# A change to a kernel

A Trainium2 kernel in Tile for eight cores. Each change is traced through the code before it is run; then its result is given, and at the end why.

## The inputs

From the reference program:

~~~python
D_MODEL = 1024
BATCH = 1
SEQ = 512
DEPTH = 1
CHUNK = 64
RET_HEADS = 8
RET_QK_DIM = 64
RET_V_DIM = 128
DSA_HEADS = 8
DSA_HEAD_DIM = 64
DSA_KV_LATENT = 128
IDX_HEADS = 8
IDX_DIM = 64
IDX_TOPK = 256
Q_BLOCK = 128
N_BUCKETS = 32
MAX_DISTANCE = 128
N_GROUPS = 4
EXPERTS_PER_GROUP = 4
N_EXPERTS = N_GROUPS * EXPERTS_PER_GROUP
EXPERT_FF = 256
EXPERT_TOPK = 2
MOE_BLOCK = 4096
ROPE_BASE = 10000.0
NORM_EPS = 1e-6
GN_EPS = 1e-5
IN_SPLITS = (RET_HEADS * RET_QK_DIM, RET_HEADS * RET_QK_DIM, RET_HEADS * RET_V_DIM, RET_HEADS * RET_V_DIM,
             DSA_HEADS * DSA_HEAD_DIM, DSA_KV_LATENT, IDX_HEADS * IDX_DIM, IDX_DIM, IDX_HEADS)
D_IN = sum(IN_SPLITS)
kernel_name = "chunk_causal_retention_dsa_hmoe_block"
_drawn_inputs = setup_float32
def setup_float32(seed: int = 0) -> dict:
    key = jax.random.key(0)
    ks = jax.random.split(key, 24)
    f = jnp.float32
    L, D = DEPTH, D_MODEL
    RV = RET_HEADS * RET_V_DIM
    DV = DSA_HEADS * DSA_HEAD_DIM
    def nrm(k, shape, scale):
        return jax.random.normal(k, shape, f) * scale
    def gain(k, shape):
        return 1.0 + 0.05 * jax.random.normal(k, shape, f)
    return {
        "x": nrm(ks[0], (BATCH, SEQ, D), 1.0),
        "c": nrm(ks[1], (BATCH, D), 1.0),
        "w_ada": nrm(ks[2], (L, D, 6 * D), 0.5 * D ** -0.5),
        "b_ada": nrm(ks[3], (L, 6 * D), 0.01),
        "norm_mix_g": gain(ks[4], (L, D)),
        "w_in": nrm(ks[5], (L, D, D_IN), D ** -0.5),
        "ret_gn_g": gain(ks[6], (L, RV)),
        "dsa_kv_norm_g": gain(ks[7], (L, DSA_KV_LATENT)),
        "w_dsa_kv_up": nrm(ks[8], (L, DSA_KV_LATENT, 2 * DSA_HEAD_DIM), DSA_KV_LATENT ** -0.5),
        "rel_bias": nrm(ks[9], (N_BUCKETS, DSA_HEADS), 0.5),
        "w_ret_out": nrm(ks[10], (L, RV, D), RV ** -0.5),
        "w_dsa_out": nrm(ks[11], (L, DV, D), DV ** -0.5),
        "w_gate": nrm(ks[12], (L, D, 2 * D), D ** -0.5),
        "b_gate": nrm(ks[13], (L, 2 * D), 0.01),
        "w_o": nrm(ks[14], (L, D, D), D ** -0.5),
        "norm_ffn_g": gain(ks[15], (L, D)),
        "w_group_router": nrm(ks[16], (L, D, N_GROUPS), D ** -0.5),
        "b_group_router": nrm(ks[17], (L, N_GROUPS), 0.01),
        "w_expert_router": nrm(ks[18], (L, D, N_EXPERTS), D ** -0.5),
        "b_expert_router": nrm(ks[19], (L, N_EXPERTS), 0.01),
        "w_exp_gate": nrm(ks[20], (L, N_EXPERTS, D, EXPERT_FF), D ** -0.5),
        "w_exp_up": nrm(ks[21], (L, N_EXPERTS, D, EXPERT_FF), D ** -0.5),
        "w_exp_down": nrm(ks[22], (L, N_EXPERTS, EXPERT_FF, D), EXPERT_FF ** -0.5),
        "norm_final_g": gain(ks[23], (D,)),
    }
def setup_float32(seed=0):
    import zlib
    import numpy as np
    out = dict(_drawn_inputs(seed))
    spreads = {}
    factors = {'b_ada': 4.94,
     'norm_mix_g': 3.725,
     'ret_gn_g': 8.0,
     'dsa_kv_norm_g': 8.0,
     'rel_bias': 4.734,
     'b_gate': 8.0,
     'norm_ffn_g': 3.402,
     'b_group_router': 8.0,
     'b_expert_router': 35.953}
    for name, (base, spread) in spreads.items():
        noise = np.random.default_rng([zlib.crc32(name.encode()), seed]).standard_normal(out[name].shape)
        drawn = base * np.exp(spread * noise) if base else spread * noise
        out[name] = __import__('jax').numpy.asarray(drawn.astype(out[name].dtype))
    for name, factor in factors.items():
        out[name] = (out[name] * factor).astype(out[name].dtype)
    return out
def setup_inputs():
    return {k: jnp.asarray(v).astype(jnp.bfloat16) for k, v in setup_float32(0).items()}
~~~

## The kernel

This version passes the check below. Parts that the changes do not touch are left out, as marked.

~~~python
import math
import ml_dtypes
import numpy as np
import concourse.bass as bass
from concourse import mybir
AF = mybir.ActivationFunctionType
ALU = mybir.AluOpType
AX = mybir.AxisListType
BF = mybir.dt.bfloat16
F16 = mybir.dt.float16
F32 = mybir.dt.float32
I16 = mybir.dt.int16
ALL = [list(range(8))]
RING = ("core_a", "core_b", "hbm")
NEG = -30000.0
NBIAS = 584
ROUNDS = 4
LEVELS = 5 ** ROUNDS
def input_shard_spec():
    return {
        "c": (None, RING),
        "w_ada": (None, RING, None),
        "w_gate": (None, None, RING),
        "b_gate": (None, RING),
        "ret_gn_g": (None, RING),
        "w_exp_gate": (None, RING, None, None),
        "w_exp_up": (None, RING, None, None),
        "w_exp_down": (None, RING, None, None),
    }
def _rel_bucket(rel):
    n = np.abs(rel)
    nf = np.maximum(n, 1).astype(np.float32)
    large = 8 + (np.log(nf / np.float32(8)) / np.float32(math.log(128 / 8)) * np.float32(8)).astype(np.int32)
    large = np.minimum(large, 15)
    return (rel > 0).astype(np.int32) * 16 + np.where(n < 8, n, large)
def _tables():
    t = {}
    t["ident"] = np.eye(128)
    E = np.zeros((64, 132))
# ... lines 40 to 42 left out
    for par in range(2):
# ... lines 44 to 56 left out
    for par in range(2):
# ... lines 58 to 72 left out
    cos, sin = np.tile(np.cos(ang), (2, 1)), np.tile(np.sin(ang), (2, 1))
# ... lines 74 to 82 left out
    t["iota"] = np.tile(np.arange(8), (128, 1))
# ... lines 84 to 117 left out
SHARE = dict(
    rl="C8", wa2="C8", w2="C8", ys="D8", wvgg="D8", wa1="G4", hfg="I4", wA="E20", wo="E20", wdo="B8",
    P="G4", hid="G4", sl="H4", PT="I4", hb="I4", sd="H4",
    hf="f2a", u32="f2a", mixa="f2a", hgf="f2b", xn="f2b", mixb="f2b", t1="f2a", t2x="f2b", hot="hg", ysum0="f2a", ysB="f2b", ysA1="f2c", ysA2="f2d", xg="f2c", u2l="f2d", junk="f2c", vf="f2c", vm="f2d", xoT="f2g", Ef="f2e", gb="f2e",
)
def kernel(tc, ins, outs):
    nc = tc.nc
    V, S, G, T, SP = nc.vector, nc.scalar, nc.gpsimd, nc.tensor, nc.sync
# ... lines 126 to 133 left out
    scr = nc.dram_tensor("bias_scr", [8, NBIAS], BF)
# ... lines 135 to 140 left out
    with ExitStack() as es:
        sb = es.enter_context(tc.sbuf_pool(name="sb", bufs=1))
        pp = es.enter_context(tc.psum_pool(name="pp", bufs=4))
        def st(shape, dt, name):
            return sb.tile(shape, dt, name=name, tag=SHARE.get(name, name))
        def ps(shape, name, dt=F32, tag="ps"):
            return pp.tile(shape, dt, name=name, tag=tag)
# ... lines 148 to 152 left out
        uo = st([128, 2, 8, 64], F16, "uo"); uG = st([128, 8, 8, 64], F16, "uG")
# ... lines 154 to 156 left out
        UPC = ((0, 2), (2, 5), (5, 8))
        u2 = [st([128, b - a, 64], BF, f"u2{i}") for i, (a, b) in enumerate(UPC)]; ug = [st([128, 8, b - a, 64], BF, f"ug{i}") for i, (a, b) in enumerate(UPC)]
        gT = st([16, 64], F16, "gT"); gTg = st([16, 8, 64], F16, "gTg")
        PCS = ((0, 4), (4, 6), (6, 7), (7, 8))
        yr = [st([128, 8, b - a, 64], BF, f"yr{i}") for i, (a, b) in enumerate(PCS)]
        os_ = st([64, 1024], BF, "os_"); w13 = st([128, 2, 2, 8, 256], BF, "w13")
        og = w13[0:64].rearrange("p a b k f -> p (a b k f)").rearrange("p (r d) -> p r d", r=8)
        cc = es.enter_context(tc.collective(
            replica_groups=ALL,
            shared_outs=[t[:] for t in (m1g, m2g, ikg, lag, uG, rt_r, dq_r, gt_r, *ug, rbg, gTg, *yr)] + [og],
            sems=19))
        sems = list(cc.sems)
        def gather(dst, src, i):
            inc = cc.remote_dma_broadcast_einops(dst, src, remote_sem=sems[i], repeat="R p f -> S p R f")
            cc.wait_inc(sems[i], inc, acquire=[dst])
        def a2a(dst, src, i):
            inc = cc.remote_dma_broadcast_einops(dst, src, remote_sem=sems[i], rearrange="R p S f -> S p R f")
            cc.wait_inc(sems[i], inc, acquire=[dst])
        def gate(ap):
            G.memset(ap, 0.0)
        es.enter_context(tc.manual_schedule())
# ... lines 178 to 184 left out
        crow = st([1, 128], BF, "crow")
        SP.dma_start(crow[:], ins["c"][:, :])
        S.dma_start(identb[:], idb_d[:, :])
        for nm_, r0, n in (("b_ada", 32, 48), ("norm_mix_g", 8, 8), ("norm_ffn_g", 16, 8), ("b_gate", 80, 2), ("ret_gn_g", 82, 1), ("dsa_kv_norm_g", 83, 1)):
            G.dma_start(vrow[r0:r0 + n], ins[nm_].rearrange("l (r d) -> (l r) d", d=128))
        wa1 = st([128, 2048], BF, "wa1")
        for a, b in ((0, 768), (768, 1408), (1408, 2048)):
# ... lines 192 to 195 left out
        wA = st([128, 8, 712], BF, "wA")
        wdkv, wiq, wik, wiw = wA[:, :, 0:128], wA[:, :, 128:640], wA[:, :, 640:704], wA[:, :, 704:712]
        for k in range(8):
            SP.dma_start(wA[:, k], win[:, k, 3584:4296])
# ... lines 200 to 203 left out
        SP.dma_start(blob[:, :nc2], blob_d[:, :nc2])
        def C(nm_):
            a, n = cols[nm_]
            return blob[:, a:a + n]
        coef = st([128, 2 * ROUNDS], F32, "coef")
        SP.dma_start(coef[:], coef_d[:, :])
        relb = st([32, 8], BF, "relb")
        SP.dma_start(relb[:], ins["rel_bias"][:, :])
        hot = st([32, NBIAS], BF, "hot")
        SP.dma_start(hot[:], hot_d[bass.ds(pid, 1)].rearrange("o b m -> b (o m)"))
        wkv = st([128, 128], BF, "wkv")
        SP.dma_start(wkv[:], ins["w_dsa_kv_up"].rearrange("l p d -> p (l d)"))
        wqk = st([128, 8, 2, 64], BF, "wqk")
        wdh = st([128, 8, 2, 64], BF, "wdh")
        SP.dma_start(wdh[:, :, 0], win[:, :, 3072:3584].rearrange("p k (c d) -> p k c d", c=8)[:, :, bass.ds(pid, 1), :].rearrange("p k o d -> p k (o d)"))
        for s in range(2):
            SP.dma_start(wqk[:, :, s], win[:, :, s * 512:(s + 1) * 512].rearrange("p k (c d) -> p k c d", c=8)[:, :, bass.ds(pid, 1), :].rearrange("p k o d -> p k (o d)"))
        iqbd = st([128, 4, 2, 4, 16], F16, "iqbd")
        dqbd = st([128, 4, 2, 4, 16], F16, "dqbd")
        wsel = [st([128, 4, 4, 2, 16], F16, f"wsel{a}") for a in range(2)]
# ... lines 224 to 233 left out
        V.memset(lo[:], 0.0)
        def heat(n):
            wps = ps([128, 256], "wps", tag="lg")
            for _ in range(n):
                T.matmul(wps[:], warm[:, 0:128], warm[:], start=True, stop=True)
        heat(5)
        cps = ps([128, 1], "cps")
        T.matmul(cps[:], crow[:], oneb[:], start=True, stop=True)
        heat(4)
        cth = st([128, 1], F32, "cth"); scT = st([128, 2], F16, "scT"); scF = st([128, 1], F32, "scF"); cT = st([128, 1], F32, "cT")
        S.activation(cth[:], cps[:], AF.Tanh, scale=0.5)
        V.tensor_scalar(cT[:], cps[:], 0.5, None, op0=ALU.mult)
        V.scalar_tensor_tensor(scF[:], cth[:], 1.0, cT[:], op0=ALU.add, op1=ALU.mult)
        V.tensor_copy(scT[:, 0:1], scF[:])
        V.tensor_tensor(scT[:, 1:2], scF[:], scT[:, 0:1], op=ALU.subtract)
        mps = ps([128, 16, 2], "mps")
        for m in range(16):
# ... lines 251 to 258 left out
        G.tensor_tensor(rstd[:], msx[:], mhalf[0:64, 0:1], op=ALU.pow)
        heat(3)
        xop = ps([128, 8, 64], "xop", BF)
        for k in range(8):
            T.transpose(xop[:, k], xo[:, k * 128:(k + 1) * 128], identb[0:64, 0:64])
        vps = ps([128, 96], "vps", BF)
        T.transpose(vps[:], vrow[:], identb[0:96, 0:96])
        heat(3)
        wikw = st([128, 8, 2, 64], BF, "wikw")
        G.tensor_copy(wikw[:, 0:4], wik[:, 0:4].unsqueeze(2).to_broadcast([128, 4, 2, 64]))
        identf = st([128, 128], F32, "identf")
        S.copy(identf[:], identb[:])
        xoT = st([128, 8, 64], F32, "xoT")
        S.copy(xoT[:], xop[:])
        vT = st([128, 96], F32, "vT")
        V.tensor_copy(vT[:], vps[:])
        ident = st([128, 128], F16, "ident")
        S.copy(ident[:], identb[:])
        dg = st([64, 64], F32, "dg")
        V.tensor_scalar(dg[:], identf[0:64, 0:64], rstd[:], None, op0=ALU.mult)
        rb = ps([128, 64], "rb")
        T.matmul(rb[:], onesf[0:64, :], dg[:], start=True, stop=True)
        heat(13)
        mod1 = st([128, 2, 8], F32, "mod1")
        V.tensor_reduce(mod1[:].rearrange("p s k -> p (s k)"), m1g[:].rearrange("p r m -> p m r"), axis=AX.X, op=ALU.add)
# ... lines 284 to 288 left out
        for a in (1, 0):
            ks = slice(4 * a, 4 * a + 4)
            V.tensor_tensor(xn[:, ks], xoT[:, ks], rb[:].unsqueeze(1).to_broadcast([128, 4, 64]), op=ALU.mult)
        ka, kb, kc = slice(0, 4), slice(4, 6), slice(6, 8)
        for eng, ks, n in ((G, kc, 2), (V, ka, 4)):
            eng.tensor_tensor(u32[:, ks], xn[:, ks], gs1[:, ks].unsqueeze(2).to_broadcast([128, n, 64]), op=ALU.mult)
            eng.tensor_tensor(u32[:, ks], u32[:, ks], mod1[:, 0, ks].unsqueeze(2).to_broadcast([128, n, 64]), op=ALU.add)
        for k in (4, 5):
            S.activation(u32[:, k], xn[:, k], AF.Identity, scale=gs1[:, k:k + 1], bias=mod1[:, 0, k:k + 1])
        V.tensor_copy(wikw[:, 4:8], wik[:, 4:8].unsqueeze(2).to_broadcast([128, 4, 2, 64]))
        for ks in (kb, ka, kc):
            S.copy(uo[:, 0, ks], u32[:, ks])
        for eng, ks in ((V, kb), (V, ka), (G, kc)):
            eng.tensor_tensor(uo[:, 1, ks], u32[:, ks], uo[:, 0, ks], op=ALU.subtract)
        ikp = ps([128, 64], "ikp")
        ikord = [(0, k) for k in (4, 5, 0, 1, 2, 3, 6, 7)] + [(1, k) for k in (4, 5, 0, 1, 2, 3, 6, 7)]
        for j, (a, k) in enumerate(ikord):
            T.matmul(ikp[:], wikw[:, k].rearrange("p a b -> p (a b)"), uo[:, a, k], start=(j == 0), stop=(j == 15))
        S.copy(ikx[:, 0], ikp[:])
        V.tensor_tensor(ikx[:, 1], ikp[:], ikx[:, 0], op=ALU.subtract)
        gather(ikg[:].rearrange("p r a q -> p r (a q)"), ikx[:].rearrange("p a q -> p (a q)"), 1)
        gather(uG[:].rearrange("p r k q -> p r (k q)"), uo[:, 0].rearrange("p k q -> p (k q)"), 2)
        gate(blob[0:1, nc2:nc2 + 2])
        def loadw(dst, src, nk, wid):
            for k in range(nk):
                for c in range(0, wid, 512):
                    SP.dma_start(dst[:, k, c:c + 512], src[:, k, c:c + 512])
        ikf = [ikg[:, :, a].rearrange("p c (j i) -> p j c i", j=8) for a in range(2)]
        iwp = ps([64, 8], "iwp")
        for a in range(2):
            for k in range(8):
                T.matmul(iwp[:], uo[:, a, k], wiw[:, k], start=(a == 0 and k == 0), stop=(a == 1 and k == 7))
        iw = st([64, 4, 8], F32, "iw")
        V.tensor_tensor(iw[:], iwp[:].unsqueeze(1).to_broadcast([64, 4, 8]), Ef[:, 128:132].unsqueeze(2).to_broadcast([64, 4, 8]), op=ALU.mult)
        def wx_chain():
            wx = ps([128, 4, 8], "wx")
            T.matmul(wx[:].rearrange("p a b -> p (a b)"), Ef[:, 0:128], iw[:].rearrange("p a b -> p (a b)"), start=True, stop=True)
            wxm = st([128, 3, 8], F32, "wxm"); wcol = st([128, 3], F32, "wcol"); wch = st([128, 3], F16, "wch"); wcl = st([128, 3], F32, "wcl")
            V.tensor_tensor(wxm[:], wx[:, 1:4], C("hm").unsqueeze(1).to_broadcast([128, 3, 8]), op=ALU.mult)
            V.tensor_reduce(wcol[:], wxm[:], axis=AX.X, op=ALU.add)
            V.tensor_copy(wch[:], wcol[:])
            G.tensor_tensor(wcl[:], wcol[:], wch[:], op=ALU.subtract)
            for eng, a, wc in ((V, 0, wcol), (G, 1, wcl)):
                for t in range(1, 4):
                    eng.tensor_scalar(wsel[a][:, t, t], C("hq").unsqueeze(1).to_broadcast([128, 2, 16]), wc[:, t - 1:t], None, op0=ALU.mult)
        for m in range(4):
            if m % 2 == 0:
                qp = ps([128, 2, 4, 16], f"iqp{m}")
            for a in range(2):
                for k in range(8):
                    T.matmul(qp[:, m % 2].rearrange("p a b -> p (a b)"), wiq[:, k, m * 128:(m + 1) * 128], uo[:, a, k], start=(a == 0 and k == 0), stop=(a == 1 and k == 7))
            if m % 2:
                for par in range(2):
                    pr = slice(par * 64, par * 64 + 64)
                    S.copy(iqbd[pr, :, par, m - 1:m + 1], qp[pr].rearrange("p m t q -> p t m q"))
                if m == 1:
                    wx_chain()
                for par in range(2):
                    pr = slice(par * 64, par * 64 + 64)
                    qv = qp[pr].rearrange("p m t q -> p t m q")
                    V.tensor_tensor(iqbd[64 - par * 64:128 - par * 64, :, par, m - 1:m + 1], qv, iqbd[pr, :, par, m - 1:m + 1], op=ALU.subtract)
        ups = []
        for a, b in ((0, 512), (512, NBIAS)):
            up = ps([8, b - a], f"up{a}", tag="lg")
            T.matmul(up[:], relb[:], hot[:, a:b], start=True, stop=True)
            ups.append(up)
        ubs = st([8, NBIAS], BF, "ubs")
        S.copy(ubs[:, 0:512], ups[0][:])
        S.copy(ubs[:, 512:], ups[1][:])
        wvgg = st([128, 8, 4, 128], BF, "wvgg")
        wvg = wvgg[:, :, 0:2]
        wg = wvgg[:, :, 2:4].rearrange("p k a b -> p k (a b)")
        SP.dma_start(blob[:, nc2:], blob_d[:, nc2:])
        for s in range(2):
            for k in range(0, 8, 2):
                SP.dma_start(wvg[:, k:k + 2, s], win[:, k:k + 2, 1024 + s * 1024:2048 + s * 1024].rearrange("p k (c d) -> p k c d", c=8)[:, :, bass.ds(pid, 1), :].rearrange("p k o d -> p k (o d)"))
            if not s:
                cs = st([128, 1156], F16, "cs")
                SP.dma_start(cs[:], cs_d[bass.ds(pid, 1)].rearrange("o p f -> p (o f)"))
                gam = st([128, 4], F32, "gam")
                SP.dma_start(scr[:, :], ubs[:])
        for a, b in ((0, 2), (2, 4), (4, 6), (6, 8)):
            SP.dma_start(wg[:, a:b], ins["w_gate"].rearrange("l (k p) d -> p (l k) d", p=128)[:, a:b])
        ush = st([128, 512], BF, "ush")
        sv = scr[:, :]
        for jj in range(2):
            SP.dma_start(ush[64 * jj:64 * jj + 64], bass.AP(tensor=sv.tensor, offset=64 * jj, ap=[[1, 8], [NBIAS, 8], [1, 512]]))
        rl = st([128, 2, 4, 512], F16, "rl")
        scp = ps([128, 512], "scp")
        def spm(t):
            W = 128 * (t + 1)
            sp_ = ps([128, W], f"sp{t}", tag="lg")
            for a in range(2):
                T.matmul(sp_[:], iqbd[:, t].rearrange("p a b c -> p (a b c)"), ikf[a][:, 0:2 * (t + 1)], start=(a == 0), stop=(a == 1))
            S.activation(rl[:, 0, t, :W], sp_[:], AF.Relu)
            V.scalar_tensor_tensor(rl[:, 1, t, :W], sp_[:], 0.0, rl[:, 0, t, :W], op0=ALU.max, op1=ALU.subtract)
        def scm(t, a, b):
            W = 128 * (t + 1)
            T.matmul(scp[:, :W], wsel[a][:, t].rearrange("p a b c -> p (a b c)"), rl[:, b, t, :W], start=(t == 3 and a + b == 0), stop=(t == 1 and b == 1))
        for t in (3, 2, 1):
            spm(t)
# ... lines 390 to 395 left out
        for k in range(8):
            T.matmul(kvp[:], uo[:, 0, k], wdkv[:, k], start=(k == 0), stop=(k == 7))
        kss = st([64, 1], F32, "kss"); kms = st([64, 1], F32, "kms"); krs = st([64, 1], F32, "krs"); jk2 = st([64, 128], BF, "jk2")
        S.activation(jk2[:], kvp[:], AF.Square, accum_out=kss[:])
# ... lines 400 to 405 left out
        V.tensor_reduce(mx[:], scp[:], axis=AX.X, op=ALU.max)
        V.tensor_tensor(rng[:], mx[:], mn[:], op=ALU.subtract)
        V.tensor_scalar(rng[:], rng[:], 1.001, 1e-25, op0=ALU.mult, op1=ALU.max)
        V.reciprocal(rsc[:], rng[:])
        V.scalar_tensor_tensor(mn[:], rng[:], -1e-3, mn[:], op0=ALU.mult, op1=ALU.add)
        vf = st([128, 512], F32, "vf")
        V.scalar_tensor_tensor(vf[:], scp[:], mn[:], C("adm"), op0=ALU.subtract, op1=ALU.mult)
        vi = st([128, 512], I16, "vi")
        V.tensor_scalar(vi[:], vf[:], rsc[:], float(LEVELS - 1), op0=ALU.mult, op1=ALU.mult)
# ... lines 415 to 420 left out
        for r in range(ROUNDS):
# ... lines 422 to 429 left out
            if r < ROUNDS - 1:
                V.scalar_tensor_tensor(t2[:], own[:].to_broadcast([128, 2]), hstep, An[:], op0=ALU.mult, op1=ALU.add)
            V.scalar_tensor_tensor(lo2[:], own[:], hstep, lo[:], op0=ALU.mult, op1=ALU.add)
            if r < ROUNDS - 1:
                V.scalar_tensor_tensor(thr[:], oth[:].to_broadcast([128, 2]), hstep, t2[:], op0=ALU.mult, op1=ALU.add)
            V.scalar_tensor_tensor(lo[:], oth[:], hstep, lo2[:], op0=ALU.mult, op1=ALU.add)
        chi = st([128, 2], F32, "chi"); t8 = st([128, 8], F32, "t8s"); j8 = st([128, 8], F32, "j8"); th = st([128, 1], F32, "th")
# ... lines 437 to 448 left out
        E = C("Em")
        def uk(k):
            return uG[:, :, k]
        bgh = st([128, 2], F32, "bgh")
# ... lines 453 to 456 left out
        wk2 = st([128, 2, 64], BF, "wk2")
        G.tensor_copy(wk2[:], wkv[:, 0:64].unsqueeze(1).to_broadcast([128, 2, 64]))
        qkp = ps([128, 512], "qkp", tag="lg")
        for k in range(8):
# ... lines 461 to 468 left out
        qkr = st([128, 512], F16, "qkr")
        S.copy(qkr[:].rearrange("p (j c i) -> p j c i", j=8, c=8), qkp[:].rearrange("p (c j i) -> p j c i", j=8, c=8))
        S.mul(dq_s[:].rearrange("p c q -> p (c q)"), dqp[:], 0.125)
        qc = st([128, 512], F16, "qc"); qs = st([128, 512], F16, "qs")
# ... lines 473 to 476 left out
        latT = st([128, 8, 8, 8], F16, "latT")
        S.copy(latT[:], lag[:].rearrange("p c (j i) -> p j c i", j=8))
        latf = latT[:].rearrange("p a b c -> p (a b c)")
        vp = ps([128, 512], "vp")
# ... lines 481 to 483 left out
        wret = st([128, 8, 1024], BF, "wret")
        loadw(wret, ins["w_ret_out"].rearrange("l (k p) d -> p (l k) d", p=128), 8, 1024)
        for a in range(0, 4096, 512):
            SP.dma_start(wa2[:, a:a + 512], wada[:, 2048 + a:2560 + a])
        wdo = st([128, 4, 1024], BF, "wdo")
        loadw(wdo, ins["w_dsa_out"].rearrange("l (k p) d -> p (l k) d", p=128), 4, 1024)
        wrt = st([128, 8, 20], BF, "wrt")
        wo = st([128, 8, 1024], BF, "wo")
        wov = ins["w_o"].rearrange("l (k p) d -> p (l k) d", p=128)
        loadw(wo, wov, 5, 1024)
        rvT = st([128, 512], F16, "rvT")
        S.copy(rvT[:].rearrange("p (j c i) -> p j c i", j=8, c=8), vp[:].rearrange("p (c j i) -> p j c i", j=8, c=8))
        dkp = ps([128, 512], "dkp")
        T.matmul(dkp[:], wk2[:].rearrange("p a b -> p (a b)"), latf, start=True, stop=True)
        dkT = st([128, 512], F16, "dkT")
        S.copy(dkT[:], dkp[:])
        dvp = ps([128, 4, 64], "dvp")
        for t in range(4):
            T.matmul(dvp[:, t], latf[:, t * 128:(t + 1) * 128], wkv[:, 64:128], start=True, stop=True)
        v2 = st([128, 4, 64], F16, "v2")
        S.copy(v2[:], dvp[:])
        qkT = []
        rp = ps([128, 512], "rp")
        T.matmul(rp[:], ident[:], qc[:], start=True, stop=False)
        T.matmul(rp[:], C("rs"), qs[:], start=False, stop=True)
        for a in range(2):
            q_ = st([64, 512], F16, f"qkT{a}")
            S.copy(q_[:], rp[64 * a:64 * a + 64])
            qkT.append(q_)
        rvp = ps([128, 4, 128], "rvp", tag="lg")
        for t in range(4):
            T.matmul(rvp[:, t], rvT[:, t * 128:(t + 1) * 128], C("cen"), start=True, stop=True)
        rv = st([128, 4, 4, 128], F16, "rv")
        S.copy(rv[:, 0], rvp[:])
        for par in range(2):
            pr = slice(par * 64, par * 64 + 64)
            S.copy(dqbd[pr, :, par], dq_r[pr].rearrange("p (m a) (t q) -> p a t m q", a=2, t=4)[:, par])
        gp_ = ps([128, 512], "gp_")
        for k in range(4):
# ... lines 523 to 526 left out
        for t in range(4):
            W = 512 - 128 * t
            rsp = ps([128, W], f"rsp{t}")
            T.matmul(rsp[:], qkT[1][:, t * 128:(t + 1) * 128], qkT[0][:, t * 128:], start=True, stop=True)
            S.copy(sd[:, t, :W], rsp[:])
            G.tensor_tensor(sd[:, t, 0:128], sd[:, t, 0:128], cs[:, 1024:1152], op=ALU.mult)
            if t == 2:
# ... lines 534 to 539 left out
        def lgm(t):
            W = 128 * (t + 1)
            lg = ps([128, W], f"lg{t}", tag="lg")
            T.matmul(lg[:], dqbd[:, t].rearrange("p a b c -> p (a b c)"), dkT[:, :W], start=True, stop=False)
            T.matmul(lg[:], C("perm"), ush[:, 384 - 128 * t:384 - 128 * t + W], start=False, stop=False)
            if t == 0:
                T.matmul(lg[:], E[0:32], C("neg0")[0:32], start=False, stop=True)
            lgs[t] = lg
# ... lines 548 to 557 left out
        P = st([128, 4, 512], F16, "P")
        nm = st([128, 4], F32, "nm"); sm = st([128, 4], F32, "sm"); ri = st([128, 4], F32, "ri")
        dgr = st([128, 4, 128], F16, "dgr")
        PT = st([128, 4, 4, 128], F16, "PT")
# ... lines 562 to 565 left out
        order = (3, 2, 1, 0)
        def rden(ta, tb):
            V.reciprocal(ri[:, ta:tb], sm[:, ta:tb])
            for t in range(tb - 1, ta - 1, -1):
                V.tensor_scalar(dgr[:, t], ident[:], ri[:, t:t + 1], None, op0=ALU.mult)
        def soft(t):
            W = 128 * (t + 1)
            V.tensor_reduce(nm[:, t:t + 1], lgs[t][:], axis=AX.X, op=ALU.max, negate=True)
            S.activation(P[:, t, :W], lgs[t][:], AF.Exp, bias=nm[:, t:t + 1], accum_out=sm[:, t:t + 1])
        def trp(t):
            ptps[t] = ps([128, t + 1, 128], f"ptp{t}", tag="lg")
            for k in range(t + 1):
                T.matmul(ptps[t][:, k], P[:, t, k * 128:(k + 1) * 128], dgr[:, t], start=True, stop=True)
        def ptc(t):
            S.copy(PT[:, t, 0:t + 1], ptps[t][:])
        S.copy(on[:], rop[:])
        G.tensor_scalar(gth[:], gth[:], gnh[:], gnh[:], op0=ALU.mult, op1=ALU.add)
        soft(3)
        for t in (2, 1, 0):
            soft(t)
        gg = [ps([128, 8, 64], f"gg{m}") for m in range(2)]
        def ggm(m, ks):
            for k in ks:
                T.matmul(gg[m][:], wg[:, k, m * 128:(m + 1) * 128], uk(k), start=(k == 0), stop=(k == 7))
# ... lines 590 to 613 left out
        ggm(1, range(6, 8))
        V.tensor_tensor(rt_s[:].rearrange("p c (j i) -> p j c i", j=8), onp[:].rearrange("p (j c i) -> p j c i", j=8, c=8),
                        sg[:].rearrange("p (c j i) -> p j c i", j=8, c=8), op=ALU.mult)
        a2a(rt_r[:], rt_s[:], 4)
        V.memset(wo[0:1, 5, 0:2], 0.0)
        loadw(wo[:, 5:], wov[:, 5:], 3, 1024)
        S.activation(gt_s[:, :, 1], gg[1][:], AF.Tanh, bias=bgh[:, 1:2], scale=0.5)
        a2a(gt_r[:].rearrange("p r m q -> p r (m q)"), gt_s[:].rearrange("p r m q -> p r (m q)"), 5)
        gate(w13[0:1, 0, 0, 0, 0:2])
        op_ = ps([128, 4, 4, 16], "op_")
        def pv(t):
            for k in range(t + 1):
                for par in range(2):
                    pr = slice(par * 64, par * 64 + 64)
                    T.matmul(op_[pr, t].rearrange("p b c -> p (b c)"), v2[:, k], PT[:, t, k, pr], start=(k == 0), stop=(k == t))
        for t in order:
            pv(t)
        mps2 = ps([128, 32, 2], "mps2")
        for m in range(32):
            T.matmul(mps2[:, m], wa2[:, m * 128:(m + 1) * 128], scT[:], start=True, stop=True)
        odT = st([128, 4, 4, 16], F16, "odT")
        S.copy(odT[:].rearrange("p m t q -> p t m q"), op_[:])
        V.tensor_reduce(m2[:], mps2[:], axis=AX.X, op=ALU.add)
        gather(m2g[:], m2[:], 6)
        ydp = ps([128, 8, 64], "ydp")
        for d in range(8):
            for k in range(4):
                T.matmul(ydp[:, d], wdo[:, k, d * 128:(d + 1) * 128], odT[:, k].rearrange("p a b -> p (a b)"), start=(k == 0), stop=(k == 3))
        yrp = [ps([128, 4, 64], f"yrp{i}") for i in range(2)]
        for d in range(8):
            for k in range(8):
                T.matmul(yrp[d // 4][:, d % 4], wret[:, k, d * 128:(d + 1) * 128], rt_r[:, k], start=(k == 0), stop=(k == 7))
        w1, w3 = w13[:, 0], w13[:, 1]
        def load13(e):
            for wi, nm_ in enumerate(("w_exp_gate", "w_exp_up")):
                for a, b in ((0, 2), (2, 4), (4, 6), (6, 8)):
                    SP.dma_start(w13[:, wi, e, a:b], ins[nm_][0, e].rearrange("(k p) f -> p k f", p=128)[:, a:b])
        load13(0)
        brt = st([1, 20], BF, "brt")
        gsel = st([16, 256], F16, "gsel")
        gfin = st([64, 1024], BF, "gfin")
        gfa = ins["norm_final_g"][:]
        w2 = st([128, 2, 2, 1024], BF, "w2")
        gv = gt_r[:].rearrange("p r m q -> p (r m) q")
        mixa = st([128, 8, 64], F32, "mixa")
        mixb = st([128, 8, 64], F32, "mixb")
        mix = st([128, 8, 64], F16, "mix")
        V.scalar_tensor_tensor(mixb[:], gv[:, 8:16], 1.0, ydp[:], op0=ALU.add, op1=ALU.mult)
        for a in range(2):
            ks = slice(4 * a, 4 * a + 4)
            V.scalar_tensor_tensor(mixa[:, ks], gv[:, ks], 1.0, yrp[a][:], op0=ALU.add, op1=ALU.mult)
            V.tensor_tensor(mix[:, ks], mixa[:, ks], mixb[:, ks], op=ALU.add)
        aop = [ps([128, 4, 64], f"aop{i}") for i in range(2)]
        for a in range(2):
            for d in range(8):
                for k in range(4 * a, 4 * a + 4):
                    T.matmul(aop[d // 4][:, d % 4], wo[:, k, d * 128:(d + 1) * 128], mix[:, k], start=(d % 4 == 0 and k == 0), stop=(d % 4 == 3 and k == 7))
        mod2 = st([128, 4, 8], F32, "mod2")
        m2f = mod2[:].rearrange("p s k -> p (s k)")
        m2a = st([128, 4, 32], F32, "m2a"); m2b = st([128, 2, 32], F32, "m2b")
        G.tensor_tensor(m2a[:], m2g[:, 0:4], m2g[:, 4:8], op=ALU.add)
        G.tensor_tensor(m2b[:], m2a[:, 0:2], m2a[:, 2:4], op=ALU.add)
        G.tensor_tensor(m2b[:, 0], m2b[:, 0], m2b[:, 1], op=ALU.add)
        G.tensor_tensor(m2f, m2b[:, 0], vT[:, 48:80], op=ALU.add)
        g1h = st([128, 8], F32, "g1h"); gs2 = st([128, 8], F32, "gs2"); ggs = st([128, 8], F32, "ggs")
        G.tensor_scalar(gs2[:], mod2[:, 2], 1.0, None, op0=ALU.add)
        G.tensor_tensor(gs2[:], gs2[:], vT[:, 16:24], op=ALU.mult)
        xg = st([128, 8, 64], F32, "xg")
        G.tensor_tensor(xg[:, 0:2], xoT[:, 0:2], gs2[:, 0:2].unsqueeze(2).to_broadcast([128, 2, 64]), op=ALU.mult)
        V.scalar_tensor_tensor(ggs[:], mod2[:, 0], 0.5, gs2[:], op0=ALU.mult, op1=ALU.mult)
        V.tensor_tensor(xg[:, 2:8], xoT[:, 2:8], gs2[:, 2:8].unsqueeze(2).to_broadcast([128, 6, 64]), op=ALU.mult)
        shf = st([128, 2, 8], F16, "shf")
        S.copy(shf[:, 0], mod2[:, 1])
        G.tensor_tensor(shf[:, 1], mod2[:, 1], shf[:, 0], op=ALU.subtract)
        G.tensor_scalar(g1h[:], mod2[:, 0], 0.5, None, op0=ALU.mult)
        cpp = ps([128, 8, 64], "cpp")
        cst = st([128, 8], F32, "cst")
        def cterm(e):
            for i in range(4 * e, 4 * e + 4):
                for k in range(8):
                    T.matmul(cpp[:, i, 0:64 - 62 * e], (w1, w3)[i % 2][:, e, k, (i // 2 % 2) * 128:(i // 2 % 2 + 1) * 128], shf[:, 0, k:k + 1].to_broadcast([128, 64 - 62 * e]), start=(k == 0), stop=(k == 7))
        h = st([128, 8, 64], F32, "h")
        sq = st([128, 8, 64], BF, "sq")
        hg = st([128, 8, 64], F32, "hg")
        sp2 = ps([64, 1], "ssp2")
        for i, (a, b) in enumerate(UPC):
            for k in range(a, b):
                V.scalar_tensor_tensor(u2[i][:, k - a], aop[k // 4][:, k % 4], ggs[:, k:k + 1], xg[:, k], op0=ALU.mult, op1=ALU.add)
            gather(ug[i][:].rearrange("p r k q -> p r (k q)"), u2[i][:].rearrange("p k q -> p (k q)"), (7, 12, 18)[i])
        cterm(0)
        heat(2)
        for a in range(2):
            ks = slice(4 * a, 4 * a + 4)
            for k in range(4 * a, 4 * a + 4):
                V.scalar_tensor_tensor(h[:, k], aop[a][:, k - 4 * a], g1h[:, k:k + 1], xoT[:, k], op0=ALU.mult, op1=ALU.add)
            S.activation(sq[:, ks], h[:, ks], AF.Square)
        gate(wrt[0:1, 0, 0:2])
        SP.dma_start(wrt[:, :, 0:4], ins["w_group_router"].rearrange("l (k p) d -> p (l k) d", p=128))
        SP.dma_start(wrt[:, :, 4:20], ins["w_expert_router"].rearrange("l (k p) d -> p (l k) d", p=128))
        SP.dma_start(brt[:, 0:4], ins["b_group_router"][:, :])
        SP.dma_start(brt[:, 4:20], ins["b_expert_router"][:, :])
        SP.dma_start(gsel[:], gsel_d[bass.ds(pid, 1)].rearrange("o b m -> b (o m)"))
        load13(1)
        for e in range(2):
            for f in range(2):
                for a in (0, 512):
                    SP.dma_start(w2[:, e, f, a:a + 512], ins["w_exp_down"][0, e, f * 128:(f + 1) * 128, a:a + 512])
        SP.dma_start(gfin[:], bass.AP(tensor=gfa.tensor, offset=0, ap=[[0, 64], [1, 1024]]))
        V.tensor_tensor(hg[:], h[:], gs2[:].unsqueeze(2).to_broadcast([128, 8, 64]), op=ALU.mult)
        u2l = st([128, 8, 64], BF, "u2l")
        for i, (a, b) in enumerate(UPC):
            V.tensor_tensor(u2l[:, a:b], hg[:, a:b], u2[i][:], op=ALU.subtract)
        pabs = {}
        def mm(i, w, ks):
            e, f = i // 2, i % 2
            if 0 in ks:
                pabs[i, w] = ps([128, 512], f"p{w}{i}", tag="lg")
            for k in ks:
                p = 0 if k < 2 else 1 if k < 5 else 2
                T.matmul(pabs[i, w][:], (w1, w3)[w][:, e, k, f * 128:(f + 1) * 128], ug[p][:, :, k - UPC[p][0]], start=(k == 0), stop=(k == 7))
        gts = st([64, 16], F16, "gts")
        def router():
            rc_ = ps([64, 20], "rc_")
            for j in range(2):
                for k in range(8):
                    T.matmul(rc_[:], shf[:, j, k:k + 1].to_broadcast([128, 64]), wrt[:, k], start=(j == 0 and k == 0), stop=False)
            T.matmul(rc_[:], ones16[0:1, 0:64], brt[:], start=False, stop=True)
            gcs = st([64, 20], F32, "gcs")
            S.copy(gcs[:], rc_[:])
            rp_ = ps([64, 20], "rp_")
            for j in range(2):
                for k in range(8):
                    p = 0 if k < 2 else 1 if k < 5 else 2
                    T.matmul(rp_[:], u2l[:, k] if j else u2[p][:, k - UPC[p][0]], wrt[:, k], start=(j == 0 and k == 0), stop=(j == 1 and k == 7))
            gl = st([64, 20], F32, "gl")
            V.scalar_tensor_tensor(gl[:], rp_[:], mse[:, 1:2], gcs[:], op0=ALU.mult, op1=ALU.add)
# ... lines 750 to 755 left out
            el = st([64, 4, 4], F32, "el")
            V.scalar_tensor_tensor(el[:], gm[:].unsqueeze(2).to_broadcast([64, 4, 4]), -1e30, gl[:, 4:20].rearrange("p (a b) -> p a b", a=4), op0=ALU.mult, op1=ALU.add)
            t8 = st([64, 8], F32, "t8")
            V.max(t8[:], el[:].rearrange("p a b -> p (a b)"))
# ... lines 760 to 762 left out
            S.activation(ee[:], el[:].rearrange("p a b -> p (a b)"), AF.Exp, bias=nv1[:])
            ew = st([64, 16], F32, "ew"); es1 = st([64, 1], F32, "es1")
            V.scalar_tensor_tensor(ew[:], el[:].rearrange("p a b -> p (a b)"), t8[:, 1:2], ee[:], op0=ALU.is_ge, op1=ALU.mult, accum_out=es1[:])
            V.tensor_tensor(gpr[:], es1[:], gse[:], op=ALU.mult)
            V.reciprocal(gpr[:], gpr[:])
            V.tensor_scalar(gts[:], ew[:], gpr[:], None, op0=ALU.mult)
        iw4 = [(i, w) for i in range(2) for w in range(2)]
        for i, w in iw4:
            mm(i, w, range(0, 2))
        for k in range(8):
            T.matmul(sp2[:], sq[:, k], ones16[:, 0:1], start=(k == 0), stop=(k == 7))
        mse = st([64, 2], F32, "mse")
        S.activation(mse[:, 0:1], sp2[:], AF.Copy, bias=1e-6, scale=1.0 / 1024)
        G.tensor_tensor(mse[:, 1:2], mse[:, 0:1], mhalf[0:64, 0:1], op=ALU.pow)
        dgx = st([64, 64], F32, "dgx")
        V.tensor_scalar(dgx[:], identf[0:64, 0:64], mse[:, 1:2], None, op0=ALU.mult)
        for i, w in iw4[:2]:
            mm(i, w, range(2, 5))
        rbx = ps([128, 64], "rbx")
        T.matmul(rbx[:], onesf[0:64, :], dgx[:], start=True, stop=True)
        S.copy(rbs[:], rbx[:])
        gather(rbg[:], rbs[:], 16)
        router()
        for i, w in iw4[2:]:
            mm(i, w, range(2, 5))
        rbf = rbg[:].rearrange("p r q -> p (r q)")
        g2d = st([128, 8, 128], F16, "g2d")
        h16 = st([128, 8, 64], F16, "h16")
        G.tensor_copy(h16[:], h[:])
        hid = st([128, 4, 512], BF, "hid")
        gb = st([128, 2, 512], BF, "gb")
        sl = st([128, 4, 512], BF, "sl")
        hb = st([128, 4, 512], BF, "hb")
        S.copy(cst[:, 0:4], cpp[:, 0:4, 0])
        t1 = st([128, 512], F32, "t1"); t2x = st([128, 512], F32, "t2x")
        for k in range(8):
            G.tensor_scalar(g2d[:, k], ident[:], mod2[:, 3, k:k + 1], None, op0=ALU.mult)
        for i, w in iw4[:2]:
            mm(i, w, range(5, 8))
        gtp = ps([16, 64], "gtp", F16)
        T.transpose(gtp[:], gts[:], ident[0:64, 0:64])
        V.tensor_copy(gT[:], gtp[:])
        gather(gTg[:], gT[:], 8)
        for i, w in iw4[2:]:
            mm(i, w, range(5, 8))
        for i in range(4):
            e = i // 2
            if i == 3:
                for w in range(2):
                    mm(i, w, range(8))
            V.tensor_tensor(t1[:], pabs[i, 0][:], rbf, op=ALU.mult)
            S.activation(sl[:, i], t1[:], AF.Silu, bias=cst[:, 2 * i:2 * i + 1])
            if e:
                V.tensor_tensor(hb[:, i], sl[:, i], gb[:, 1], op=ALU.mult)
            V.tensor_tensor(t2x[:], pabs[i, 1][:], rbf, op=ALU.mult)
            V.scalar_tensor_tensor((hid if e else hb)[:, i], t2x[:], cst[:, 2 * i + 1:2 * i + 2], (hb if e else sl)[:, i], op0=ALU.add, op1=ALU.mult)
            if i == 1:
                mm(2, 0, range(8))
                cterm(1)
                S.copy(cst[:, 4:8], cpp[:, 4:8, 0])
                for e2 in range(2):
                    gbp = ps([128, 512], f"gbp{e2}")
                    T.matmul(gbp[:], gsel[:, e2 * 128:(e2 + 1) * 128], gTg[:].rearrange("p r q -> p (r q)"), start=True, stop=True)
                    S.copy(gb[:, e2], gbp[:])
                mm(2, 1, range(8))
                for j in range(2):
                    V.tensor_tensor(hid[:, j], hb[:, j], gb[:, 0], op=ALU.mult)
        yst = st([128, 4096], BF, "ys")
        yps = {}
        def ymm(d, f, hv=None):
            rhs = hid[:, f] if hv is None else hid[:, f, hv * 256:hv * 256 + 256]
            T.matmul(yps[d, hv][:].rearrange("p a b -> p (a b)"), w2[:, f // 2, f % 2, d * 128:(d + 1) * 128], rhs, start=(f == 0), stop=(f == 3))
        ysum = st([128, 4, 4, 64], F16, "ysum0")
        ysB = st([128, 2, 4, 64], F16, "ysB"); ysA1 = st([128, 4, 2, 64], F16, "ysA1"); ysA2 = st([128, 4, 1, 64], F16, "ysA2")
        for i, (a, b) in enumerate(PCS):
            yv = yst[:, 512 * a:512 * b].rearrange("p (r k q) -> p r k q", r=8, q=64)
            for d in range(a, b):
# ... lines 840 to 844 left out
                elif d == 7:
                    V.tensor_tensor(ysum[:], yr[0][:, 0:4], yr[0][:, 4:8], op=ALU.add)
                    for hv in range(2):
                        yps[d, hv] = ps([128, 4, 64], f"yp{d}{hv}", tag="lg")
                        for f in range(4):
                            ymm(d, f, hv)
                        (V.tensor_copy, S.copy)[hv](yv[:, 4 * hv:4 * hv + 4, 0], yps[d, hv][:])
                    continue
                elif d > 2:
# ... lines 854 to 856 left out
                ymm(d, 3)
                (V.tensor_copy if d % 2 else S.copy)(yv[:, :, d - a], yps[d, None][:])
            a2a(yr[i][:].rearrange("p r k q -> p r (k q)"), yst[:, 512 * a:512 * b].rearrange("p (r f) -> p r f", r=8), (9, 10, 11, 17)[i])
        hfg = st([64, 1024], F32, "hfg")
# ... lines 861 to 865 left out
        V.tensor_tensor(ysA2[:], yr[2][:, 0:4], yr[2][:, 4:8], op=ALU.add)
        for i, (a, b) in enumerate(PCS):
            hps.append(ps([64, (b - a) * 128], f"hps{i}"))
            for k in range(a, b):
                T.matmul(hps[i][:, (k - a) * 128:(k - a + 1) * 128], h16[:, k], ident[:], start=(k == a), stop=False)
        for i, (a, b) in enumerate(PCS):
            src, nr = ((ysB, 2), (ysA1, 4), (ysA2, 4), (yr[3], 8))[i]
            for k in range(a, b):
                for r in range(nr):
                    T.matmul(hps[i][:, (k - a) * 128:(k - a + 1) * 128], src[:, r, k - a], g2d[:, k], start=False, stop=(k == b - 1 and r == nr - 1))
            n = (b - a) * 128
            S.activation(sj[:, :n], hps[i][:], AF.Square, scale=1.0 / 32, accum_out=fs[:, i:i + 1])
# ... lines 878 to 892 left out
~~~

## The check

Each version is built for the chip and then run in the instruction-level simulator with its race detector on. The run must end, and the outputs must be finite and agree with the reference within bounds. A version can fail by a data race, a semaphore race, a deadlock, NaN or inf, wrong values, a read of memory that it has not written, or a refusal by the build. The simulator fills memory that was never written with NaN and refuses most reads of bytes that still belong to an earlier tile. Tile gives a tile its slot at its first write; tiles of one tag take their slots in the order in which the code first writes them, while other ready work may be reordered; a deadlock over slots is found when the kernel is built.

## Change 1, to the kernel above

~~~diff
--- before.py
+++ after.py
@@ -332,21 +332,17 @@
                 for t in range(1, 4):
                     eng.tensor_scalar(wsel[a][:, t, t], C("hq").unsqueeze(1).to_broadcast([128, 2, 16]), wc[:, t - 1:t], None, op0=ALU.mult)
         for m in range(4):
-            if m % 2 == 0:
-                qp = ps([128, 2, 4, 16], f"iqp{m}")
+            qp = ps([128, 4, 16], f"iqp{m}")
             for a in range(2):
                 for k in range(8):
-                    T.matmul(qp[:, m % 2].rearrange("p a b -> p (a b)"), wiq[:, k, m * 128:(m + 1) * 128], uo[:, a, k], start=(a == 0 and k == 0), stop=(a == 1 and k == 7))
-            if m % 2:
-                for par in range(2):
-                    pr = slice(par * 64, par * 64 + 64)
-                    S.copy(iqbd[pr, :, par, m - 1:m + 1], qp[pr].rearrange("p m t q -> p t m q"))
-                if m == 1:
-                    wx_chain()
-                for par in range(2):
-                    pr = slice(par * 64, par * 64 + 64)
-                    qv = qp[pr].rearrange("p m t q -> p t m q")
-                    V.tensor_tensor(iqbd[64 - par * 64:128 - par * 64, :, par, m - 1:m + 1], qv, iqbd[pr, :, par, m - 1:m + 1], op=ALU.subtract)
+                    T.matmul(qp[:].rearrange("p a b -> p (a b)"), wiq[:, k, m * 128:(m + 1) * 128], uo[:, a, k], start=(a == 0 and k == 0), stop=(a == 1 and k == 7))
+            halves = (slice(0, 64), slice(64, 128))
+            for par in range(2):
+                S.copy(iqbd[halves[par], :, par, m], qp[halves[par]])
+            for par in range(2):
+                V.tensor_tensor(iqbd[halves[1 - par], :, par, m], qp[halves[par]], iqbd[halves[par], :, par, m], op=ALU.subtract)
+            if m == 1:
+                wx_chain()
         ups = []
         for a, b in ((0, 512), (512, NBIAS)):
             up = ps([8, b - a], f"up{a}", tag="lg")
@@ -644,11 +640,11 @@
             for k in range(8):
                 T.matmul(yrp[d // 4][:, d % 4], wret[:, k, d * 128:(d + 1) * 128], rt_r[:, k], start=(k == 0), stop=(k == 7))
         w1, w3 = w13[:, 0], w13[:, 1]
-        def load13(e):
-            for wi, nm_ in enumerate(("w_exp_gate", "w_exp_up")):
-                for a, b in ((0, 2), (2, 4), (4, 6), (6, 8)):
-                    SP.dma_start(w13[:, wi, e, a:b], ins[nm_][0, e].rearrange("(k p) f -> p k f", p=128)[:, a:b])
-        load13(0)
+        def load13(e, pairs):
+            for a in pairs:
+                for wi, nm_ in enumerate(("w_exp_gate", "w_exp_up")):
+                    SP.dma_start(w13[:, wi, e, a:a + 2], ins[nm_][0, e].rearrange("(k p) f -> p k f", p=128)[:, a:a + 2])
+        load13(0, (0, 2))
         brt = st([1, 20], BF, "brt")
         gsel = st([16, 256], F16, "gsel")
         gfin = st([64, 1024], BF, "gfin")
@@ -686,12 +682,11 @@
         S.copy(shf[:, 0], mod2[:, 1])
         G.tensor_tensor(shf[:, 1], mod2[:, 1], shf[:, 0], op=ALU.subtract)
         G.tensor_scalar(g1h[:], mod2[:, 0], 0.5, None, op0=ALU.mult)
-        cpp = ps([128, 8, 64], "cpp")
         cst = st([128, 8], F32, "cst")
         def cterm(e):
             for i in range(4 * e, 4 * e + 4):
                 for k in range(8):
-                    T.matmul(cpp[:, i, 0:64 - 62 * e], (w1, w3)[i % 2][:, e, k, (i // 2 % 2) * 128:(i // 2 % 2 + 1) * 128], shf[:, 0, k:k + 1].to_broadcast([128, 64 - 62 * e]), start=(k == 0), stop=(k == 7))
+                    T.matmul(cpp[:, i, 0:2], (w1, w3)[i % 2][:, e, k, (i // 2 % 2) * 128:(i // 2 % 2 + 1) * 128], shf[:, 0, k:k + 1].to_broadcast([128, 2]), start=(k == 0), stop=(k == 7))
         h = st([128, 8, 64], F32, "h")
         sq = st([128, 8, 64], BF, "sq")
         hg = st([128, 8, 64], F32, "hg")
@@ -700,8 +695,10 @@
             for k in range(a, b):
                 V.scalar_tensor_tensor(u2[i][:, k - a], aop[k // 4][:, k % 4], ggs[:, k:k + 1], xg[:, k], op0=ALU.mult, op1=ALU.add)
             gather(ug[i][:].rearrange("p r k q -> p r (k q)"), u2[i][:].rearrange("p k q -> p (k q)"), (7, 12, 18)[i])
-        cterm(0)
-        heat(2)
+            if i == 0:
+                gate(w13[0:1, 0, 0, 4, 0:2])
+                load13(0, (4, 6))
+        heat(9)
         for a in range(2):
             ks = slice(4 * a, 4 * a + 4)
             for k in range(4 * a, 4 * a + 4):
@@ -713,7 +710,7 @@
         SP.dma_start(brt[:, 0:4], ins["b_group_router"][:, :])
         SP.dma_start(brt[:, 4:20], ins["b_expert_router"][:, :])
         SP.dma_start(gsel[:], gsel_d[bass.ds(pid, 1)].rearrange("o b m -> b (o m)"))
-        load13(1)
+        load13(1, (0, 2, 4, 6))
         for e in range(2):
             for f in range(2):
                 for a in (0, 512):
@@ -793,12 +790,14 @@
         gb = st([128, 2, 512], BF, "gb")
         sl = st([128, 4, 512], BF, "sl")
         hb = st([128, 4, 512], BF, "hb")
-        S.copy(cst[:, 0:4], cpp[:, 0:4, 0])
         t1 = st([128, 512], F32, "t1"); t2x = st([128, 512], F32, "t2x")
         for k in range(8):
             G.tensor_scalar(g2d[:, k], ident[:], mod2[:, 3, k:k + 1], None, op0=ALU.mult)
         for i, w in iw4[:2]:
             mm(i, w, range(5, 8))
+        cpp = ps([128, 8, 64], "cpp")
+        cterm(0)
+        S.copy(cst[:, 0:4], cpp[:, 0:4, 0])
         gtp = ps([16, 64], "gtp", F16)
         T.transpose(gtp[:], gts[:], ident[0:64, 0:64])
         V.tensor_copy(gT[:], gtp[:])
~~~

### Trace

**Step 1. The hunks.**
- Hunk 1: the score-query projection. One PSUM tile `iqp{m}` of `[128, 4, 16]` per m (tag "ps", four slots) replaces one `[128, 2, 4, 16]` tile per pair. Copies into `iqbd` go per m, and `wx_chain()` runs after the m=1 subtractions.
- Hunk 2: `load13(e, pairs)`. At the old place only k 0 to 3 of expert 0 are loaded into `w13`.
- Hunk 3: the early `cpp` tile goes, and `cterm` writes 2 columns for both experts.
- Hunk 4: inside the `UPC` loop, at i=0, a memset on `w13[0:1, 0, 0, 4, 0:2]` and the load of k 4 to 7. `cterm(0); heat(2)` becomes `heat(9)` (tag "lg").
- Hunk 5: `load13(1, (0, 2, 4, 6))`.
- Hunk 6: `cpp`, `cterm(0)` and the copy to `cst[:, 0:4]` come after `mm(i, w, range(5, 8))` of the first pair.

**Step 2. Does the new indexing fill `iqbd` with the same values?** `iqbd` is `[128, 4(t), 2(par), 4(m), 16]`. The old source was `qp` as (m, t, q), rearranged to (t, m, q) against `iqbd[pr, :, par, m - 1:m + 1]`.

The new source `qp[halves[par]]` is `[64, 4(t), 16]`, and `iqbd[halves[par], :, par, m]` is `[64, 4(t), 16]`. For m=0, par=0, partitions 0-63 receive the rounded value, and the residual goes to `halves[1]`, 64-127; the old slice `64 - par * 64:128 - par * 64` gives 64:128 as well. For par=1 the rounded value goes to 64-127 and the residual to 0-63. By m=3 all four m, both par and all 128 partitions are written, which is what `spm` reads through `iqbd[:, t]`. The values match.

**Step 3. Are the operands legal?** `S.copy` reads PSUM and writes fp16 to SBUF. The subtraction has one PSUM input and one SBUF input, both starting on the same partition, and writes SBUF. The Trainium skill's PSUM page allows a VectorE instruction one tensor input from PSUM, and here there is exactly one. The matmul output is 64 fp32 columns, 256 bytes, within one bank. Each tile has a single group, started at a=0, k=0 and stopped at a=1, k=7, so no other group's start can clear its bits midway.

**Step 4. Can the "ps" slots lock up here?** First writes run `ikp, iwp, iqp0, iqp1, wx, iqp2, iqp3`. `wx` can reuse `ikp`'s slot, freed by `S.copy(ikx[:, 0], ikp[:])` and the subtraction after it. `iqp2` can reuse `iwp`'s, freed by the write of `iw`. `iqp3` can reuse `iqp0`'s, freed by the m=0 subtractions.

The V queue holds the m=0 subtractions, the m=1 subtractions, then the `wx` reads. The subtractions wait only on matmuls and S copies issued earlier; the `wx` reads wait on a matmul that needs only `ikp` freed. None waits on a later instruction. Lines between `iqp3` and `scp` are partly left out, but every tile above is freed by instructions already queued, so nothing lingers into them.

**Step 5. Is `w13` expert 0 fully loaded before it is read?** The first call runs a=0 (wi 0, 1), then a=2: k 0-3 of both matrices. The call in the loop runs a=4, then a=6: k 4-7. Each slice is `a:a + 2` on both sides, `[128, 2, 256]`. Together they make the old eight DMAs.

The readers are `mm(i, w, range(0, 2))`, then 2-4, then 5-7, and `cterm(0)`. In program order all follow both calls, so Tile has each write recorded before each read. `cterm(0)` used to follow the complete load; it now follows both halves.

**Step 6. Does the second gate order correctly, or block a queue for ever?** `gate(w13[0:1, 0, 0, 4, 0:2])` touches k=4 of `w1`, partition 0. The next DMA writes `w13[:, 0, 0, 4:6]`, which covers those bytes, so a write-after-write dependency makes the DMA wait and the zeros are replaced. The first half never touches k=4.

SP then stalls until GpSimd passes that memset, which stands behind the sending of `u2[0]`. Does that sending need something SP would load later? It needs `aop`, `ggs` and `xg`. `aop` uses `wo`, whose `loadw(wo[:, 5:], ...)` precedes `load13` on SP, and `mix`, built from `wdo` and `wret`, also loaded earlier. The blocked SP loads (`wrt`, `brt`, `gsel`, expert 1, `w2`, `gfin`) serve only later code. There is no cycle.

**Step 7. `og` aliases `w13`; could a peer's write meet the moved read?** `og` is a view of `w13[0:64]` and is a shared destination. The send into it is in left-out lines; the name `os_` suggests the end. The moved `cterm(0)` reads `w13`, but its result reaches `cst[:, 0:4]`, which every i=0 and i=1 `sl`/`hb` uses, hence `hid` and the `yst` that goes out. It also stands on TensorE before `mm(3, ...)` and `cterm(1)`, which already read `w13` later; the TensorE page says matmuls complete in program order. The window of reads does not grow.

**Step 8. `cpp` in its new place.** The closure `cterm` looks up `cpp` when called, and both calls follow its assignment. "ps" first writes are now `aop0, aop1, ssp2, rbx, rc_, rp_, cpp, gtp, gbp0, gbp1`. Before `cpp`, `ssp2` is freed by the `mse` activation, `rbx` by the `rbs` copy, `rc_` by `gcs`, `rp_` by `gl`. `cpp` lives until `S.copy(cst[:, 4:8], ...)`, with `gtp`, `gbp0` and `gbp1` in the other three slots. Those need only earlier tiles freed. `hps0` to `hps3` come after all of these have been read.

**Step 9. Is anything unwritten read from `cpp`?** `cterm(0)` writes columns 0:2 of rows i=0..3; the copy reads `cpp[:, 0:4, 0]`, all written. `cterm(1)` writes rows 4..7, and its copy reads 4:8. Each row's eight matmuls finish before the next row starts. A start clears the bank's bits but not its data, per the Trainium skill's PSUM page, so finished rows keep their sums. The 2-column width is what `64 - 62 * e` already gave for e=1; column 0 is the same product as with 64 columns.

`cst[:, 0:4]` is written on ScalarE before the i=0 `AF.Silu` and before the V instruction that takes `cst[:, 1:2]`.

**Step 10. `heat(9)` and the "lg" slots.** `wps` is one tile, written nine times and never read; it is freed after its last matmul. The four `pabs` tiles for i=0, 1 then take the four slots as before. `mm(2, 0, ...)` still waits for i=0's V reads, which precede it. Those reads use `cst[:, 0:2]`; the copy's matmuls come before on TensorE, so V is not stuck behind a matmul queued after `mm(2, 0)`.

**Step 11. Weighing.** Nothing followed ends in a failure. The riskiest new access is the late load of k 4-7 of `w13`. It is closed by `gate(w13[0:1, 0, 0, 4, 0:2])` overlapping the first DMA of `load13(0, (4, 6))`, with every reader later in the code. The remaining doubt is the unprinted lines around the `og` send and lines 390-395. The forecast is that the version passes.

Verdict before the run: it passes the check (chance of passing: 88 in 100).

### Result

The version passed the check.

## Why change 1 passed

A near version read memory that it had not written, or went out of bounds:

~~~text
concourse.bass_interp.WorkerFailure: Worker process crashed during simulation: 1 (exit code 1), 2 (exit code 1), 3 (exit code 1), 4 (exit code 1), 5 (exit code 1), 6 (exit code 1), 7 (exit code 1), 8 (exit code 1)
Worker 1 raised RuntimeError: Attempt to read data for psum tensor cpp_1155 (id: 57) accessed memory that's potentially conflicting with
- yrp0_987 (line 147, id: 53)
- ssp2_1160 (line 147, id: 58)
(The other workers' errors are in this exception's `raised
~~~

From that version to this one:

~~~diff
--- before.py
+++ after.py
@@ -683,10 +683,9 @@
         G.tensor_tensor(shf[:, 1], mod2[:, 1], shf[:, 0], op=ALU.subtract)
         G.tensor_scalar(g1h[:], mod2[:, 0], 0.5, None, op0=ALU.mult)
-        cpp = ps([128, 8, 64], "cpp")
         cst = st([128, 8], F32, "cst")
         def cterm(e):
             for i in range(4 * e, 4 * e + 4):
                 for k in range(8):
-                    T.matmul(cpp[:, i, 0:64 - 62 * e], (w1, w3)[i % 2][:, e, k, (i // 2 % 2) * 128:(i // 2 % 2 + 1) * 128], shf[:, 0, k:k + 1].to_broadcast([128, 64 - 62 * e]), start=(k == 0), stop=(k == 7))
+                    T.matmul(cpp[:, i, 0:2], (w1, w3)[i % 2][:, e, k, (i // 2 % 2) * 128:(i // 2 % 2 + 1) * 128], shf[:, 0, k:k + 1].to_broadcast([128, 2]), start=(k == 0), stop=(k == 7))
         h = st([128, 8, 64], F32, "h")
         sq = st([128, 8, 64], BF, "sq")
@@ -792,5 +791,4 @@
         sl = st([128, 4, 512], BF, "sl")
         hb = st([128, 4, 512], BF, "hb")
-        S.copy(cst[:, 0:4], cpp[:, 0:4, 0])
         t1 = st([128, 512], F32, "t1"); t2x = st([128, 512], F32, "t2x")
         for k in range(8):
@@ -798,5 +796,7 @@
         for i, w in iw4[:2]:
             mm(i, w, range(5, 8))
+        cpp = ps([128, 8, 64], "cpp")
         cterm(0)
+        S.copy(cst[:, 0:4], cpp[:, 0:4, 0])
         gtp = ps([16, 64], "gtp", F16)
         T.transpose(gtp[:], gts[:], ident[0:64, 0:64])
~~~

The version could most easily have broken where the first half of `cst` is filled. `S.copy(cst[:, 0:4], cpp[:, 0:4, 0])` needs `cterm(0)` to have written rows 0 to 3 of `cpp` first. In this version the three lines stand as `cpp = ps(...)`, `cterm(0)`, then the copy. Column 0 of each of the four rows is therefore written by eight matmuls before it is read, and Tile orders the copy after them.

The near version had moved `cterm(0)` behind `mm(i, w, range(5, 8))` but left the copy above it, ahead of the `g2d` loop. The copy was then traced before any printed write of `cpp`. The deciding rule comes from the check's text: a tile gets its slot at its first write, and most reads of bytes that still belong to an earlier tile are refused.

The message fits. It refuses a read of `cpp_1155` and names `yrp0_987` and `ssp2_1160` as tiles its memory may conflict with; likely both used the same "ps" bytes. It does not print the instruction. The original kernel kept its copy at the early place safely, because there `cterm(0)` ran before `heat(2)`.

The trace in hindsight. The forecast was right. Step 9 decided it: it checks that `cterm(0)` writes rows 0 to 3 before the copy reads them. Step 8 adds the slot order.

Step 10 is false in "Those reads use `cst[:, 0:2]`": the V reads of `pabs` multiply by `rbf` only. Columns 0 and 1 of `cst` enter through the Silu bias and the later `scalar_tensor_tensor`.

Step 4 is false in "needs only `ikp` freed": the `wx` matmul also reads `iw`, which an earlier V instruction writes, so its conclusion stands. Its "Lines between `iqp3` and `scp` are partly left out" holds only up to the first write of `scp`; up to its tile call every line is printed.

Step 6 guesses that the memset "stands behind the sending of `u2[0]`", and step 7 guesses where `og` is sent, in left-out lines. The pass shows that neither did harm in the simulator; it does not confirm the guesses, and no chip run is shown.

Step 11 is false in saying that the late load "is closed by" the gate. The memset only delays that DMA; the reads are right because every reader stands after both `load13` calls for expert 0, as step 5 says.

To carry over. When matmuls that fill a PSUM tile are moved later, check that every read of the tile moves behind them too; the place of the tile call does not protect the read, since Tile gives the slot at the first write.
